# A change to a kernel

A Trainium2 kernel in Tile. Each change is traced through the code before it is run; then its result is given, and at the end why.

## The inputs

From the reference program:

~~~python
D_MODEL = 2048
BATCH = 1
SEQ = 256
DEPTH = 2
N_A_LAYERS = DEPTH // 2
N_B_LAYERS = DEPTH - N_A_LAYERS
SSD_EXPAND = 2
SSD_D_INNER = SSD_EXPAND * D_MODEL
SSD_HEAD_DIM = 64
SSD_N_HEADS = SSD_D_INNER // SSD_HEAD_DIM
SSD_N_GROUPS = 8
SSD_HEADS_PER_GROUP = SSD_N_HEADS // SSD_N_GROUPS
SSD_D_STATE = 128
SSD_CONV_W = 4
SSD_CHUNK = 256
SSD_BC_DIM = SSD_N_GROUPS * SSD_D_STATE
SSD_CONV_DIM = SSD_D_INNER + 2 * SSD_BC_DIM
SSD_IN_DIM = SSD_D_INNER + SSD_CONV_DIM + SSD_N_HEADS
DIL_PATTERNS = ((128, 1), (512, 4), (2048, 16))
DIL_N_GROUPS = len(DIL_PATTERNS)
DIL_HEADS = 8
DIL_HEAD_DIM = 128
DIL_Q_WIDTH = DIL_N_GROUPS * DIL_HEADS * DIL_HEAD_DIM
DIL_OUT_WIDTH = DIL_HEADS * DIL_HEAD_DIM
DIL_IN_DIM = DIL_Q_WIDTH + DIL_OUT_WIDTH
DIL_KV_DIM = 2 * DIL_Q_WIDTH
DIL_BLOCK = 128
DEEPNORM_ALPHA = (2 * DEPTH) ** 0.25
DEEPNORM_BETA = (8 * DEPTH) ** -0.25
LN_EPS = 1e-5
RMS_EPS = 1e-5
kernel_name = "hybrid_yoco_ssd_dilated_alibi_deepnorm"
def setup_inputs(seed: int = 0) -> dict:
    key = jax.random.key(seed)
    ks = jax.random.split(key, 20)
    f32 = jnp.float32
    nA, nB, D = N_A_LAYERS, N_B_LAYERS, D_MODEL
    nrm = lambda k, shp, sc: jax.random.normal(k, shp, f32) * sc
    dt0 = jnp.exp(jax.random.uniform(ks[8], (nA, SSD_N_HEADS), f32,
                                     np.log(1e-3), np.log(1e-1)))
    return {
        "x": nrm(ks[0], (BATCH, SEQ, D), 1.0),
        "c": nrm(ks[1], (BATCH, D), 1.0),
        "ada_w": nrm(ks[2], (DEPTH, D, 3 * D), 0.1 * D ** -0.5),
        "ada_b": nrm(ks[3], (DEPTH, 3 * D), 0.01),
        "ln_g": 1.0 + nrm(ks[4], (DEPTH, D), 0.01),
        "ln_b": nrm(ks[5], (DEPTH, D), 0.01),
        "a_in_w": nrm(ks[6], (nA, D, SSD_IN_DIM), D ** -0.5),
        "a_conv_w": nrm(ks[7], (nA, SSD_CONV_W, SSD_CONV_DIM), SSD_CONV_W ** -0.5),
        "a_conv_b": nrm(ks[9], (nA, SSD_CONV_DIM), 0.01),
        "a_dt_bias": dt0 + jnp.log(-jnp.expm1(-dt0)),
        "a_A_log": jnp.log(jax.random.uniform(ks[10], (nA, SSD_N_HEADS), f32, 1.0, 16.0)),
        "a_D": 1.0 + nrm(ks[11], (nA, SSD_N_HEADS), 0.01),
        "a_norm_g": 1.0 + nrm(ks[12], (nA, SSD_D_INNER), 0.01),
        "a_out_w": nrm(ks[13], (nA, SSD_D_INNER, D), DEEPNORM_BETA * SSD_D_INNER ** -0.5),
        "kv_w": nrm(ks[14], (D, DIL_KV_DIM), D ** -0.5),
        "b_in_w": nrm(ks[15], (nB, D, DIL_IN_DIM), D ** -0.5),
        "b_out_w": nrm(ks[16], (nB, DIL_OUT_WIDTH, D), DEEPNORM_BETA * DIL_OUT_WIDTH ** -0.5),
    }
def setup_inputs(seed=0):
    import zlib
    import numpy as np
    out = dict(_drawn_inputs(seed))
    spreads = {}
    factors = {'ada_b': 6.572, 'ln_g': 4.032, 'ln_b': 3.886, 'a_conv_b': 8.0, 'a_D': 8.0, 'a_norm_g': 8.0}
    for name, (base, spread) in spreads.items():
        noise = np.random.default_rng([zlib.crc32(name.encode()), seed]).standard_normal(out[name].shape)
        drawn = base * np.exp(spread * noise) if base else spread * noise
        out[name] = __import__('jax').numpy.asarray(drawn.astype(out[name].dtype))
    for name, factor in factors.items():
        out[name] = (out[name] * factor).astype(out[name].dtype)
    return out
~~~

## The kernel

This version passes the check below. Parts that the changes do not touch are left out, as marked.

~~~python
import heapq
import random
from contextlib import ExitStack
import numpy as np
import concourse.bass as bass
import concourse.tile as tile
from concourse import mybir
from concourse._compat import with_exitstack
F32 = mybir.dt.float32
F32R = mybir.dt.float32r
I32 = mybir.dt.int32
AF = mybir.ActivationFunctionType
# ... lines 13 to 15 left out
DRAM = bass.MemoryType.DRAM
P = 128
L = 256
D = 2048
KT = D // P
DI = 4096
G = 8
HPG = 8
NH = 64
# ... lines 25 to 38 left out
CI, CC, CB, CT, CM, NCONST = 0, 128, 144, 240, 368, 624
NKEY = 768
WSUB = [("bc", g) for g in (2, 4, 6)]
CD, CA, NBIAS = 0, NKEY, 2 * NKEY
# ... lines 43 to 47 left out
        self.tiles = tiles
# ... lines 49 to 52 left out
def trunk(ctx, tc, xT, x, ada0, crow, par, cst, bias, lnrow, ada, wdt, win, wsub, wout, wkv, wk, wbin, wbout, out):
    nc = tc.nc
    del PINS[:]
    V, S, T = nc.vector, nc.scalar, nc.tensor
    cons = ctx.enter_context(tc.tile_pool(name="cons", bufs=1))
    wp = ctx.enter_context(tc.tile_pool(name="wp", bufs=3))
    act = ctx.enter_context(tc.tile_pool(name="act", bufs=1))
    sm = ctx.enter_context(tc.tile_pool(name="sm", bufs=2))
    dr = ctx.enter_context(tc.tile_pool(name="dr", bufs=2, space=DRAM))
    mm = ctx.enter_context(tc.tile_pool(name="mm", bufs=4, space=PSUM))
    aux = None
    def bcast(dst, src, off=0):
        nc.sync.dma_start(dst, bass.AP(tensor=src.tensor, offset=src.offset + off,
                                       ap=[[0, P], [1, dst.shape[-1]]]))
    cb_ = cons.tile([P, D], F32, name="cb_")
# ... lines 68 to 71 left out
    def pv(name):
        a, b = OFF[name]
        return prm[:, a - NB:b - NB]
    ident = cc[:, CI:CI + 128]
# ... lines 76 to 84 left out
    def load_piece(src, n=1):
        raw = wp.tile([P, 1024], F32, name="raw", bufs=6)
        for c_ in parts(1024, n):
            m = nc.sync.dma_start(raw[:, c_], src[:, c_])
            note("half" if n > 1 else "piece", m)
        return raw
    def split(raw, into=None, n=1):
        hi, lo = into or [wp.tile([P, 1024], F32R, name=n_, bufs=4) for n_ in ("whi", "wlo")]
        for c_ in parts(1024, n):
            a = S.activation(hi[:, c_], raw[:, c_], AF.Copy)
            m = V.tensor_tensor(lo[:, c_], raw[:, c_], hi[:, c_].bitcast(F32), op=ALU.subtract)
            if n > 1:
                note("low", m)
                note("high", a)
        return hi.rearrange("p (k n) -> p k n", k=2), lo.rearrange("p (k n) -> p k n", k=2)
    def stir(to, n, after=None):
# ... lines 101 to 104 left out
    jobs = []
# ... lines 106 to 111 left out
    def cm_piece(src, q, ps, ahi, alo, k0=0, k1=KT, raw=None, n=1):
        hi, lo = split(load_piece(src[q]) if raw is None else raw, n=n)
# ... lines 114 to 126 left out
    def cm_part(part, ps, w, k, kt, both, high, first):
        hi, lo = w
# ... lines 129 to 138 left out
    def cm_wide(src, both, high, rate=(0, 1), k0=0):
        ps = acc_pair()
# ... lines 141 to 147 left out
    def join(ps, dst):
        for n in range(2):
            S.activation(dst[:, n, :], ps[n][:, 1, :], AF.Copy)
            V.tensor_tensor(dst[:, n, :], ps[n][:, 0, :], dst[:, n, :], op=ALU.add)
    def cm_join(src, dst, rate=(0, 1)):
# ... lines 153 to 162 stand in the diff
                h_, l_ = ahi(kt)[:, b * P:b * P + P], alo(kt)[:, b * P:b * P + P]
                begin = T.matmul(ps[b], h_, hi[:, k, :], start=kt == k0, stop=False)
                T.matmul(ps[b], h_, lo[:, k, :], start=False, stop=False)
                end = T.matmul(ps[b], l_, hi[:, k, :], start=False, stop=kt == k1 - 1)
        recent[0] = begin
        return end
    def tm_pair():
        return [mm.tile([P, 512], F32, name="acc") for _ in range(2)]
    def tm_chunk(src, ahi, alo, nk=KT, rate=(0, 1), k0=0, pre=None, keep=()):
        ps = tm_pair()
        n = nk // 2 - len(keep)
        for q in range(k0 // 2, n):
            if pre:
                pre(q)
            tm_piece(src, q, ps, ahi, alo, k0, nk)
            background(*rate)
        held = [(q, split(load_piece(src[q]), into=into)) for q, into in zip(range(n, nk // 2), keep)]
        for b in range(2):
            for q, w in held:
                tm_mults(q, w, ps, ahi, alo, k0, nk, (b,))
        return ps
    def split_act(dst_hi, dst_lo, val, hi_engine=None):
        S.activation(dst_hi, val, AF.Copy)
        V.tensor_tensor(dst_lo, val, dst_hi.bitcast(F32), op=ALU.subtract)
    sm.tile([P, 84], F32, name="pad", bufs=1)
# ... lines 188 to 192 left out
        V.tensor_scalar(sh, v.bitcast(I32), 1, None, op0=ALU.logical_shift_right)
# ... lines 194 to 201 left out
    mod = [cons.tile([P, KT, 3], F32, name=f"mod{i}") for i in range(2)]
    gated = [dr.tile([D], F32, name=f"gated{i}", bufs=1) for i in range(2)]
    adab = cc[:, CB:CT].rearrange("p (i k j) -> p i k j", i=2, j=3)
    def shift(i, kt):
# ... lines 206 to 213 stand in the diff
        return raw
    def ada_parts(layer, kind, ct):
        if layer or kind == "gate" or ct > 1:
            return [slice(0, D)]
# ... lines 218 to 220 left out
    def ada_dot(layer, kind, ct, raw, first=None, rest=None):
        j = KIND.index(kind)
        to = mod[layer][:, ct, j:j + 1]
        cuts = ada_parts(layer, kind, ct)
        n = len(cuts)
        if n == 1:
            V.scalar_tensor_tensor(raw, raw, 1.0, cb_, op0=ALU.mult, op1=ALU.mult, accum_out=to)
            return
        sums = ada_sums(ct, n)
        for i, c_ in enumerate(cuts):
            part = rest[:, j] if ct == 0 and i == 2 else raw[:, c_]
            note(("dot", ct), V.scalar_tensor_tensor(part, part, 1.0, cb_[:, c_], op0=ALU.mult,
                                                     op1=ALU.mult, accum_out=sums[:, j, i:i + 1]))
        if kind == "shift":
            V.tensor_copy(sums[:, :, n], adab[:, 0, ct, 0:2])
            m = mod[0][:, ct, 0:2]
            note(("dot", ct), V.tensor_reduce(m, sums, axis=AX.X, op=ALU.add))
            note(("dot", ct), V.tensor_tensor(m, first[1 - ct][0][:, :, 0], m, op=ALU.add))
    def ada_sums(ct, n):
        return mod[ct][:, :2 * n + 2, 2].rearrange("p (j i) -> p j i", j=2)
# ... lines 241 to 260 stand in the diff
            jobs.pop(0)()
    def high_low():
        t = [act.tile([P, KT // 2, 2, L], F32R, name=f"act{i}") for i in range(2)]
        return Halves(t), Halves([x[:, :, 0, :] for x in t]), Halves([x[:, :, 1, :] for x in t])
    hp, hhi, hlo = high_low()
    with ExitStack() as cA:
        pa = cA.enter_context(tc.tile_pool(name="pa", bufs=1))
        y = [pa.tile([P, 2, 512], F32, name=f"y{g}") for g in range(G)]
        def as_cm(t):
            return t.rearrange("p b n -> p (b n)").rearrange("p (i l) -> p i l", i=4)
        dtT = pa.tile([P, 2, NH], F32, name="dtT")
        vv = pa.tile([P, 128], F32, name="vv")
# ... lines 273 to 288 stand in the diff
                S.activation(acc, ps, AF.Identity, bias=pv("convb")[:, ct:ct + 1], scale=w[:, 3:4])
                for j in (2, 1, 0):
                    o = 3 - j
                    V.scalar_tensor_tensor(acc[:, o:], ps[:, :L - o], w[:, j:j + 1], acc[:, o:],
                                           op0=ALU.mult, op1=ALU.add)
                S.activation(dst, acc, AF.Silu)
            def bc_conv(g, t):
                for i in range(2):
# ... lines 297 to 322 stand in the diff
                return hlo[:, kt, :]
            def product(kind, g, pre=None):
                src, k0, part = begun.get((kind, g), (None, 0, None))
# ... lines 326 to 337 stand in the diff
                    if g not in sz:
                        sz[g] = p0.tile([P, 2, 512], F32, name="sz")
                    for b in range(2):
                        if part is not None:
                            V.tensor_tensor(part[:, b, :], ps[b], part[:, b, :], op=ALU.add)
                        S.activation(sz[g][:, b, :], part[:, b, :] if part is not None else ps[b], AF.Silu)
                    return
                t = []
                for w in range(2):
                    ps = cm_wide(wsub[2 * WSUB.index((kind, g)) + w], hp, hhi, rate=R, k0=k0)
                    for n in range(2):
                        if part is None:
                            t.append(p0.tile([P, L], F32, name="ct", bufs=4))
                            S.activation(t[-1], ps[n][:, 1, :], AF.Copy)
                            V.tensor_tensor(t[-1], ps[n][:, 0, :], t[-1], op=ALU.add)
                        else:
                            t.append(part[:, 2 * w + n, :])
                            for i in range(2):
                                V.tensor_tensor(t[-1], ps[n][:, i, :], t[-1], op=ALU.add)
                bc_conv(g, t)
            with ExitStack() as c0:
                pe = c0.enter_context(tc.tile_pool(name="pe", bufs=2))
                ex = c0.enter_context(tc.tile_pool(name="ex", bufs=4, space=PSUM))
                first = [acc_pair(ex), acc_pair(ex)]
                cols = [(0, kind, kt) for kt in range(KT) for kind in ("scale", "shift")]
                raws, xts, late = [], {}, []
# ... lines 364 to 371 left out
                def h_step():
                    _, kind, kt = cols[h_step.i]
                    raw = raws[h_step.i]
# ... lines 375 to 381 left out
                    if kind == "shift":
# ... lines 383 to 385 left out
                        if kt > 1:
                            S.activation(t, xts[kt // 2][:, kt % 2, :], AF.Identity, bias=shift(0, kt), scale=scale(0, kt))
                            S.activation(hhi[:, kt, :], t, AF.Copy)
                        else:
                            note("hhi", S.activation(hhi[:, kt, :], xts[0][:, kt, :], AF.Identity, bias=shift(0, kt), scale=scale(0, kt)))
                            note(("dot", kt), V.tensor_scalar(t, xts[0][:, kt, :], scale(0, kt), shift(0, kt), op0=ALU.mult, op1=ALU.add))
# ... lines 392 to 404 stand in the diff
                            n = -2 if sum(o[0] == -2 for o in order) == sum(o[0] == -1 for o in order) else -1
                            order.append((n, sum(o[0] == n for o in order), False))
                        else:
# ... lines 408 to 414 stand in the diff
                        k, q, _ = order[len(pieces)]
                        pieces.append(load_piece(source[k][q], 2 if len(pieces) < 4 else 1))
                flat = [t.rearrange("p b n -> p (b n)") for t in (y[6], y[7], szt[1])]
                cw = [[flat[0][:, i * L:i * L + L] for i in range(4)] + [flat[1][:, i * L:i * L + L] for i in (2, 3)],
# ... lines 419 to 464 left out
                def dt_product(raw):
                    raw = raw.rearrange("p (k n) -> p k n", n=NH)
                    pd = mm.tile([P, 2, L], F32, name="acc")
                    w = [wp.tile([P, 1024], F32R, name=n_, bufs=4).rearrange("p (k j n) -> p k j n", j=2, n=NH) for n_ in ("whi", "wlo")]
                    for i in range(2):
                        hi, r = w[i][:, :, 0, :], raw[:, 8 * i:8 * i + 8, :]
# ... lines 471 to 474 left out
                    row = pe.tile([P, L + NH], F32, name="dtrow", bufs=1)
# ... lines 476 to 479 left out
                    pt = mm.tile([P, 2, L], F32, name="acc")[:, 0, :128]
# ... lines 481 to 484 left out
                for i, (k, q, ends) in enumerate(order):
                    fetch_piece()
                    if i == 16:
                        note("later", nc.sync.dma_start(prm, par[:, NB:]))
                    if i == 20:
                        note("later", nc.sync.dma_start(cc[:, CT:], cst[:, CT:]))
# ... lines 491 to 503 stand in the diff
                        del begin[k]
                        for w in range(2):
                            place = part[k][1][:, w, :] if z else part[k][1][:, 2 * w:2 * w + 2, :]
# ... lines 507 to 515 left out
                f, half, low, dots = noted["first"], noted["half"], noted["low"], noted[("dot", 1)]
# ... lines 517 to 523 left out
                line = dot[:2] + dot[3:5] + dot[2:3] + dot[5:] + low[0:4:2] + noted["hlo"][:1] + low[4:5] + dots[:2] + low[6:7] + dots[2:] + \
                    low[1:4:2] + noted["hlo"][1:2] + low[5::2]
                PINS.extend(zip(line[1:], line))
                high, hhis = noted["high"], noted["hhi"]
                PINS.extend([(hhis[0], high[0]), (high[2], hhis[0]), (hhis[1], high[1]), (high[3], hhis[1])] +
# ... lines 529 to 539 stand in the diff
            aT = aT.rearrange("p (b h) -> p b h", b=2)
            V.scalar_tensor_tensor(e, vv, -1.0, vv, op0=ALU.mult, op1=ALU.max)
            S.activation(e, e, AF.Exp, scale=-1.0)
            V.tensor_scalar(s_, e, 2.0, None, op0=ALU.add)
# ... lines 544 to 553 left out
            pc = aux.tile([P, 512], F32, name="aux")[:, :192].rearrange("p (b h) -> p b h", b=3)
# ... lines 555 to 561 left out
            pr = aux.tile([P, 512], F32, name="aux")[:64, :L]
# ... lines 563 to 566 left out
            def stage1(g):
                pcb = aux.tile([P, 512], F32, name="aux")[:, :384].rearrange("p (a n) -> p a n", a=3)
# ... lines 569 to 575 left out
                for w in range(2):
# ... lines 577 to 586 left out
                    V.tensor_tensor(seg.rearrange("p h b n -> p h (b n)"), seg.rearrange("p h b n -> p h (b n)"),
                                    cb[:, 0:2, :].rearrange("p b n -> p (b n)")[:, None, :].to_broadcast([P, 4, L]),
                                    op=ALU.mult)
                    segs.append(seg)
# ... lines 591 to 604 stand in the diff
                ss = sm.tile([P, 2], F32, name="ss")
                po = aux.tile([P, 512], F32, name="aux")
                T.matmul(po, cb[:, 2, :], xo, start=True, stop=True)
                V.tensor_tensor(xo.rearrange("p (h e) -> p h e", h=HPG), po.rearrange("p (h e) -> p h e", h=HPG),
# ... lines 609 to 611 left out
                    py = aux2.tile([P, 512], F32, name="py")
# ... lines 613 to 621 left out
            def stage3(g, rs):
                for b in range(2):
                    S.activation(y[g][:, b, :], y[g][:, b, :], AF.Copy, scale=rs[:, b:b + 1])
            product("z", 0)
# ... lines 626 to 641 stand in the diff
                if q == 2:
                    stage3(G - 2, rs)
# ... lines 644 to 671 stand in the diff
        u = [pu.tile([P, D], F32, name=f"u{b}") for b in range(2)]
        st = [sm.tile([P, 4, 6], F32, name=f"st{b}", bufs=1) for b in range(2)]
        def residual(c, ps, b, gate_, xres, stats):
# ... lines 675 to 683 left out
        def ln_scale(blocks=(0, 1), stats=None, shift_too=True):
# ... lines 685 to 702 left out
        cols1 = [(1, kind, kt) for kt in range(KT) for kind in ("scale", "shift")] + \
                [(1, "gate", kt) for kt in range(KT)]
        for n in range(4):
            ps = tm_chunk(wout[n], lambda kt: yhi[kt // 16][:, kt % 16, :], lambda kt: ylo[kt // 4][:, kt % 4, :],
# ... lines 707 to 713 stand in the diff
            for b in range(2):
                xr = pn.tile([P, 512], F32, name="xr", bufs=2)
                nc.sync.dma_start(xr, x[b * P:b * P + P, c])
# ... lines 717 to 719 left out
        drain()
# ... lines 721 to 732 left out
        def x_tiles(kt, pool, name, blocks=(0, 1)):
            pt = aux.tile([P, 512], F32, name="aux")[:, :P * len(blocks)]
# ... lines 735 to 754 left out
    pb = ctx.enter_context(tc.tile_pool(name="pb", bufs=1, reuse_waits="tile"))
# ... lines 756 to 758 left out
    with ExitStack() as cL:
        pl = cL.enter_context(tc.tile_pool(name="pl", bufs=3, reuse_waits="tile"))
        R = (2, 5)
        blocks = [(wk[6 * hq + 2 * g + w], kk[hq][:, g, 2 * w:2 * w + 2, :])
# ... lines 763 to 767 left out
        def open_block(b):
# ... lines 769 to 772 left out
            for q in range(NOPEN // 2):
                if b == 0:
                    ws.append([split(load_piece(src[q])) for src, _ in values[:2]])
                for ps, (hi, lo) in zip(pss, ws[q]):
                    for k in range(4):
                        low, k = k // 2, k % 2
                        h_, l_ = (t[:, 2 * q + k, b * P:b * P + P] for t in (xhi, xlo))
# ... lines 780 to 784 left out
        pss, ws = [[], []], []
# ... lines 786 to 790 left out
        for q in range(NOPEN // 2, KT // 2):
            for i in range(NOPEN if q == NOPEN // 2 else 2 * q + 4, min(2 * q + 6, KT)):
                x_tiles(i, pl, "xtmp")
            for ps, (src, _) in zip(pss, values):
# ... lines 795 to 802 stand in the diff
            values_out(tm_chunk(src, hx, lx, rate=R), dst)
        drain()
        ada_bias(1, slice(0, KT), slice(0, 2))
        for kt in range(KT):
# ... lines 807 to 810 left out
        for n in range(4):
            cs_ = slice(512 * n, 512 * n + 512)
            lnr = [pl.tile([P, 512], F32, name=f"lnr{i}", bufs=2) for i in range(2)]
            for i in range(2):
                bcast(lnr[i], lnrow, i * D + 512 * n)
            for b in range(2):
                V.tensor_tensor(u[b][:, cs_], u[b][:, cs_], lnr[0], op=ALU.mult)
                V.tensor_tensor(u[b][:, cs_], u[b][:, cs_], lnr[1], op=ALU.add)
# ... lines 819 to 833 stand in the diff
            h = 4 * hq + i
            bi = pc2.tile([P, NKEY], F32, name="bi", bufs=2)
            for g, c in ((1, slice(0, P)), (2, slice(P, 2 * P)), (0, slice(2 * P, NKEY))):
                V.scalar_tensor_tensor(bi[:, c], dmat[:, c], SLOPES[g * H + h], amask[:, c], op0=ALU.mult, op1=ALU.add)
# ... lines 838 to 841 left out
                pq = aux.tile([P, 512], F32, name="aux")
# ... lines 843 to 869 left out
    def z_gate(hq, qq):
        for w in range(2):
            z = qq[:, 1, 2 * w:2 * w + 2, :]
            cm_join(wbin[2 * (6 + hq) + w], z)
            S.activation(z, z, AF.Silu)
        V.tensor_tensor(qq[:, 0], qq[:, 0], qq[:, 1], op=ALU.mult)
    qs = [queries(0)]
# ... lines 877 to 882 stand in the diff
    oglo = pb.tile([P, H, L], F32R, name="vt0")
    for hq in range(2):
        c = slice(4 * hq, 4 * hq + 4)
# ... lines 886 to 899 left out
        ps = tm_chunk(wbout[n], *og, nk=H)
# ... lines 901 to 903 left out
    spare = {"hi": pb.tile([P, 3, 1024], F32R, name="kk1"), "lo": pb.tile([P, 3, 1024], F32R, name="vt1")}
    held = []
    for i in range(8):
        into = [spare[h][:, i, :] if i < 3 else pf.tile([P, 1024], F32R, name=f"{h}{i}") for h in ("hi", "lo")] \
# ... lines 908 to 910 left out
    rows = wp.tile([P, 1024], F32, name="raw", bufs=6)[:, :512]
# ... lines 912 to 917 left out
    ps = [tm_pair() for _ in range(2)]
# ... lines 919 to 939 left out
    po = [(aux if c % 2 else aux2).tile([P, 512], F32, name="aux" if c % 2 else "po") for c in range(4)]
# ... lines 941 to 943 left out
    for po_, c in chunks[-1:] + chunks[:-1]:
        k, c = c.start // 512, slice(c.start % 512, c.start % 512 + c.stop - c.start)
        first = T.matmul(po_, pick[:, k, :], rhi[:, c], start=True, stop=False)
# ... lines 947 to 974 left out
    for _, c in list(a.ap)[1:]:
        n *= c
    return n
# ... lines 978 to 985 stand in the diff
        n = _n(ins[0])
        if "float32r" in str(ins[0].dtype):
            return (n / 2400 + 0.0133 if n < 512 else 0.2268), 0.177 + n / 2400, None, 0
# ... lines 989 to 995 left out
    ps = any(str(a.bass_ap.tensor.space) == bass.MemoryType.PSUM for a in ins + [o])
# ... lines 997 to 1013 left out
def graph(ins):
    nodes, tiles, live, lastpe = [], {}, {}, {}
    for x in ins:
# ... lines 1017 to 1023 stand in the diff
        for a, w in [(a, False) for a in _aps(x.ins)] + [(a, True) for a in _aps(x.outs)]:
            b = a.bass_ap
# ... lines 1026 to 1031 left out
            if psum or str(t.space) == bass.MemoryType.DRAM:
                mask, p0, p1 = 1, 0, 1
            else:
# ... lines 1035 to 1047 left out
                mask, p0, p1 = _masks[key]
# ... lines 1049 to 1079 left out
    nodes, tiles = graph(ins)
    ordinal, bytag = {}, {}
    for t, (tag, rec, first) in tiles.items():
# ... lines 1083 to 1117 left out
    nodes, tiles, bytag, ordinal, rng = build(ins, pools)
# ... lines 1119 to 1125 left out
        a, b, bufs, full, part = rng[tag]
# ... lines 1127 to 1141 left out
    for t, (tag, rec, first) in tiles.items():
# ... lines 1143 to 1145 left out
        nodes[first].allocs = [q for q in nodes[first].allocs if tiles[q][0] in rng]
# ... lines 1147 to 1150 left out
def forward(P, key, hold, penalty=1.3):
    nodes, tiles, bytag, ordinal, rng = P
# ... lines 1153 to 1175 left out
    def release(i):
        v = nodes[i]
        if v.allocs:
            for t in v.allocs:
                waiting[tiles[t][0]][ordinal[t]] = i
# ... lines 1181 to 1202 left out
    def begin(i, t):
# ... lines 1204 to 1225 left out
        for j in v.succ:
            w = nodes[j]
            g = (t + (v.lat + 0.034 if w.pred[i] == 2 and v.e != "PE" else v.occ)) if (v.e == w.e and v.e != "SP") else t if not w.pred[i] else (fin[i] + (sem(w.e) if v.e and w.e else 0.0))
# ... lines 1229 to 1356 left out
    nodes, tiles, bytag, ordinal, rng = P
# ... lines 1358 to 1409 left out
    first = [i for i in range(n) if cnt[i] == 0]
# ... lines 1411 to 1431 left out
    assert all(x is not None for x in r), sum(x is None for x in r)
# ... lines 1433 to 1437 left out
    P = prepare(ins, tc.info.pools, PINS)
# ... lines 1439 to 1500 left out
    z, xs, bb, cc, dt = (w[:, a:b] for a, b in ((0, 4096), (4096, 8192), (8192, 9216), (9216, 10240), (10240, 10304)))
    bc = np.stack([bb.reshape(D, G, P), cc.reshape(D, G, P)], 2).reshape(D, 2048)
    win = _pieces(np.concatenate([bc, xs, z], 1))
# ... lines 1504 to 1529 left out
~~~

## The check

Each version is built for the chip and then run in the instruction-level simulator with its race detector on. The run must end, and the outputs must be finite and agree with the reference within bounds. A version can fail by a data race, a semaphore race, a deadlock, NaN or inf, wrong values, a read of memory that it has not written, or a refusal by the build. The simulator fills memory that was never written with NaN and refuses most reads of bytes that still belong to an earlier tile. Tile gives a tile its slot at its first write; tiles of one tag take their slots in the order in which the code first writes them, while other ready work may be reordered; a deadlock over slots is found when the kernel is built. The race detector takes semaphore waits and drains, with what follows from them, as order. Queue order serves between TensorE's matmuls and transposes, except in the row-tile case below; on another engine it does not order a compute instruction's write after an earlier compute instruction's read, whatever the distance. It also counts as data races, when nothing orders them, two engines on one PSUM bank and 32-partition quadrant, reads included; two matmuls from different row tiles of one tiling mode into one bank and quadrant; and two Pool instructions in which different Q7 cores both read or both write the same 16 partitions, the cores being counted from each operand's start partition. A wait on an engine's compute instruction covers its earlier compute instructions. Most reads of SBUF or PSUM bytes last written under another tensor's name are refused, padding included.

## Change 1, to the kernel above

~~~diff
--- before.py
+++ after.py
@@ -153,10 +153,21 @@
         join(cm_wide(src, xp, xhi, rate), dst)
     def tiles(ps):
         return [ps[n // 2][:, n % 2, :] for n in range(4)]
-    def tm_piece(src, q, ps, ahi, alo, k0=0, k1=KT, raw=None, n=1):
-        tm_mults(q, split(load_piece(src[q]) if raw is None else raw, n=n), ps, ahi, alo, k0, k1, range(2))
-    def tm_mults(q, w, ps, ahi, alo, k0, k1, blocks):
+    def tm_piece(src, q, ps, ahi, alo, k0=0, k1=KT, raw=None, n=1, late=False):
+        tm_mults(q, split(load_piece(src[q]) if raw is None else raw, n=n), ps, ahi, alo, k0, k1, range(2), late)
+    def tm_mults(q, w, ps, ahi, alo, k0, k1, blocks, late=False):
         hi, lo = w
+        if late:
+            for b in blocks:
+                for k in range(4):
+                    low, k = k // 2, k % 2
+                    h_, l_ = (t(2 * q + k)[:, b * P:b * P + P] for t in (ahi, alo))
+                    if low:
+                        T.matmul(ps[b], l_, hi[:, k, :], start=False, stop=k == 1 and 2 * q + 2 == k1)
+                        continue
+                    T.matmul(ps[b], h_, hi[:, k, :], start=2 * q + k == k0, stop=False)
+                    T.matmul(ps[b], h_, lo[:, k, :], start=False, stop=False)
+            return
         for k in range(2):
             kt = 2 * q + k
             for b in blocks:
@@ -206,8 +217,8 @@
         return mod[i][:, kt, 0:1]
     def scale(i, kt):
         return mod[i][:, kt, 1:2]
-    def ada_load(pool, layer, kind, ct):
-        raw = pool.tile([P, D], F32, name="araw", bufs=2)
+    def ada_load(pool, layer, kind, ct, bufs=2):
+        raw = pool.tile([P, D], F32, name="araw", bufs=bufs)
         for c_ in ada_loads(layer, kind, ct):
             m = nc.sync.dma_start(raw[:, c_], ada[layer, KIND.index(kind), ct][:, c_])
             note((kind, ct, layer), m)
@@ -241,20 +252,23 @@
     def ada_bias(layer, kts, kinds):
         m = mod[layer][:, kts, kinds]
         V.tensor_tensor(m, m, adab[:, layer, kts, kinds], op=ALU.add)
-    def gate_out(layer):
-        ada_bias(layer, slice(0, KT), slice(2, 3))
-        pt = aux.tile([P, 512], F32, name="aux")[:KT, :P]
-        T.transpose(pt, mod[layer][:, :, 2], ident)
-        row = sm.tile([KT, P], F32, name="row", bufs=1)
+    def gate_out(layer, k0=0, k1=KT):
+        ada_bias(layer, slice(k0, k1), slice(2, 3))
+        pt = aux.tile([P, 512], F32, name="aux")[:k1 - k0, :P]
+        T.transpose(pt, mod[layer][:, k0:k1, 2], ident)
+        row = sm.tile([KT, P], F32, name="row", bufs=1)[:k1 - k0]
         V.tensor_copy(row, pt)
-        nc.sync.dma_start(gated[layer].rearrange("(k p) -> k p", p=P), row)
-    def queue(pool, cols):
-        loaded = [ada_load(pool, *cols[0])]
+        nc.sync.dma_start(gated[layer].rearrange("(k p) -> k p", p=P)[k0:k1], row)
+    def queue(pool, cols, bufs=2):
+        loaded = [ada_load(pool, *cols[0], bufs=bufs)]
         def step(i):
             raw = loaded.pop(0)
+            if bufs == 1:
+                ada_dot(*cols[i], raw)
             if i + 1 < len(cols):
-                loaded.append(ada_load(pool, *cols[i + 1]))
-            ada_dot(*cols[i], raw)
+                loaded.append(ada_load(pool, *cols[i + 1], bufs=bufs))
+            if bufs == 2:
+                ada_dot(*cols[i], raw)
         jobs.extend(lambda i=i: step(i) for i in range(len(cols)))
     def drain():
         while jobs:
@@ -273,16 +287,31 @@
         cumT = pa.tile([P, 2, NH], F32, name="cumT")
         dec = pa.tile([P, 2, NH], F32, name="dec")
         cumd = dr.tile([64, L], F32, name="cumd", bufs=1)
+        back = [dr.tile([3 + L, 512], F32, name=f"back{i}", bufs=1) for i in range(2)]
+        def mod4(t):
+            return t.rearrange("p (r j) -> p r j", r=4)
+        def y_tiles(g):
+            for j in range(0, 4, 2):
+                pt = aux.tile([P, 512], F32, name="aux").rearrange("p (i l) -> p i l", i=2)
+                for i in range(2):
+                    for b in range(2):
+                        T.transpose(pt[:, i, b * P:b * P + P], y[g][:, b, (j + i) * P:(j + i) * P + P], ident)
+                for i in range(2):
+                    ct = 4 * g + j + i
+                    w, hi = pv("normg")[:, ct:ct + 1], mod4(yhi[g // 4][:, ct % 16, :])
+                    t = pt[:, i, :].rearrange("p (j r) -> p r j", r=4)
+                    S.activation(hi, t, AF.Copy, scale=w)
+                    V.scalar_tensor_tensor(mod4(ylo[g][:, j + i, :]), t, w, hi.bitcast(F32), op0=ALU.mult, op1=ALU.subtract)
         with ExitStack() as cS:
             wp1 = cS.enter_context(tc.tile_pool(name="wp1", bufs=2))
             p0 = cS.enter_context(tc.tile_pool(name="p0", bufs=2))
             szt = [p0.tile([P, 2, 512], F32, name="sz") for _ in range(2)]
             begun = {("z", 0): (win[12], 6, szt[0]), ("z", 1): (win[13], 4, szt[1]),
-                     ("xs", 1): (win[5], 4, y[1]), ("bc", 2): (win[1], 4, as_cm(y[2])),
+                     ("xs", 1): (win[5], 4, y[1]), ("bc", 2): (win[1], 4, as_cm(pa.tile([P, 2, 512], F32, name="spare"))),
                      ("z", 2): (win[14], 14, y[3]), ("bc", 4): (win[2], 12, as_cm(y[5])), ("z", 4): (win[16], 6, y[6]),
-                     ("z", 3): (win[15], 12, y[4]), ("z", 6): (win[18], 10, p0.tile([P, 2, 512], F32, name="z6", bufs=1)),
+                     ("z", 3): (win[15], 12, y[4]), ("xs", 2): (win[6], 10, y[2]),
                      ("z", 5): (win[17], 8, y[7])}
-            bc, sz = {}, dict(enumerate(szt))
+            xs, bc, sz = {}, {}, dict(enumerate(szt))
             def conv(ps, ct, dst):
                 w = pv("convw")[:, 4 * ct:4 * ct + 4]
                 acc = p0.tile([P, L], F32, name="cacc", bufs=3)
@@ -297,26 +326,34 @@
                     bc[g + i] = p0.tile([P, 2, L], F32, name="bcm", bufs=3)
                     conv(t[2 * i], 32 + g + i, bc[g + i][:, 0, :])
                     conv(t[2 * i + 1], 40 + g + i, bc[g + i][:, 1, :])
-            def xs_conv(g, ps):
-                w = p0.tile([P, 4, 512], F32, name="crow", bufs=1)
-                rows = crow.offset + g * 5 * 512
-                nc.sync.dma_start(w, bass.AP(tensor=crow.tensor, offset=rows, ap=[[0, P], [512, 4], [1, 512]]))
-                taps = []
+            def xs_conv(g, t):
+                xs[g] = p0.tile([P, 4, L], F32, name="xs", bufs=1)
+                for i in range(4):
+                    conv(t[i], 4 * g + i, xs[g][:, i, :])
+            def x_conv(g, ps, part):
+                x_, d = y[g], back[g % 2]
+                w = px.tile([P, 5, 512], F32, name="crow", bufs=1)
+                nc.sync.dma_start(w, bass.AP(tensor=crow.tensor, offset=crow.offset + g * 5 * 512,
+                                             ap=[[0, P], [512, 5], [1, 512]]))
                 for b in range(2):
-                    taps.append([p0.tile([P, 512], F32, name=f"tap{j}", bufs=2) for j in range(3)])
-                    for j in range(3):
-                        V.tensor_tensor(taps[b][j], ps[b], w[:, j, :], op=ALU.mult)
-                    V.tensor_tensor(y[g][:, b, :], ps[b], w[:, 3, :], op=ALU.mult)
-                def add(dst, src):
-                    nc.gpsimd.dma_start(dst, src, accum_op=ALU.add)
-                for b in range(2):
-                    for j in (2, 1, 0):
-                        o = 3 - j
-                        add(y[g][o:, b, :], taps[b][j][:P - o])
-                        if b:
-                            add(y[g][:o, b, :], taps[0][j][P - o:])
-                    add(y[g][:, b, :], bass.AP(tensor=crow.tensor, offset=rows + 4 * 512, ap=[[0, P], [1, 512]]))
-                S.activation(y[g], y[g], AF.Silu)
+                    if part is not None:
+                        V.tensor_tensor(x_[:, b, :], ps[b], x_[:, b, :], op=ALU.add)
+                    else:
+                        S.activation(x_[:, b, :], ps[b], AF.Copy)
+                def rows(o):
+                    return bass.AP(tensor=d.tensor, offset=d.offset + o * 512, ap=[[512, P], [P * 512, 2], [1, 512]])
+                def times(t, j):
+                    V.tensor_tensor(t, t, w[:, j:j + 1, :].to_broadcast([P, 2, 512]), op=ALU.mult)
+                nc.sync.dma_start(rows(3), x_)
+                moved = [px.tile([P, 2, 512], F32, name=f"moved{j}", bufs=1) for j in range(3)]
+                for j in (2, 1, 0):
+                    nc.sync.dma_start(moved[j], rows(j))
+                times(x_, 3)
+                V.tensor_tensor(x_, x_, w[:, 4:5, :].to_broadcast([P, 2, 512]), op=ALU.add)
+                for j in (2, 1, 0):
+                    times(moved[j], j)
+                    V.tensor_tensor(x_, x_, moved[j], op=ALU.add)
+                S.activation(x_, x_, AF.Silu)
             def hh_(kt):
                 return hhi[:, kt, :]
             def hl_(kt):
@@ -326,12 +363,7 @@
                 if src is None:
                     src = win[{"bc": g // 2, "xs": 4 + g, "z": 12 + g}[kind]]
                 if kind == "xs":
-                    ps = tm_chunk(src, hh_, hl_, rate=R, k0=k0)
-                    if part is not None:
-                        for b in range(2):
-                            V.tensor_tensor(part[:, b, :], ps[b], part[:, b, :], op=ALU.add)
-                        ps = [part[:, b, :] for b in range(2)]
-                    xs_conv(g, ps)
+                    x_conv(g, tm_chunk(src, hh_, hl_, rate=R, k0=k0), part)
                     return
                 if kind == "z":
                     ps = tm_chunk(src, hh_, hl_, rate=R, k0=k0, pre=pre)
@@ -392,13 +424,13 @@
                         late.append(lambda: note("hlo", V.tensor_tensor(hlo[:, kt, :], t, hhi[:, kt, :].bitcast(F32),
                                                                         op=ALU.subtract)))
                 h_step.i = 0
-                names = "z0 z1 x1 b2 z2 b4 z4 z3 z6 z5".split()
+                names = "z0 z1 x1 b2 z2 b4 z4 z3 x2 z5".split()
                 part = {n: p[1:] for n, p in zip(names, begun.values())}
                 two = "h"
                 order = []
                 for row in ("b4:0. z3:0. h h z1:0. z0:0. z2:0. b2:0 x1:0", "b2:1. x1:1. z1:1. z4:0 z4:1 h h",
-                            "z4:2. z0:1 z0:2. z5:0 h h", "z5:1 z5:2 z5:3. z6:0 z6:1 h h",
-                            "z6:2 z6:3 z6:4. b4:1 b4:2 h h", "b4:3 b4:4 b4:5. z3:1 z3:2 h h",
+                            "z4:2. z0:1 z0:2. z5:0 h h", "z5:1 z5:2 z5:3. x2:0 x2:1 h h",
+                            "x2:2 x2:3 x2:4. b4:1 b4:2 h h", "b4:3 b4:4 b4:5. z3:1 z3:2 h h",
                             "z3:3 z3:4 z3:5. z2:1 z2:2 h h", "h h z2:3 z2:4 z2:5 z2:6."):
                     for w in row.split():
                         if w == two:
@@ -408,7 +440,7 @@
                             order.append((w[:2], int(w[3]), w[-1] == "."))
                 order[-5:-5] = [("dt", 0, False)]
                 source = {"dt": wdt, -2: win[0], -1: win[4], **{n: p[0] for n, p in zip(names, begun.values())}}
-                pss = {-2: first[0], -1: [t.rearrange("p a l -> p (a l)") for t in first[1]]}
+                pss = {-2: first[0], -1: first[1]}
                 pieces = []
                 def fetch_piece():
                     if len(pieces) < len(order):
@@ -491,13 +523,13 @@
                     if k == "dt":
                         dt_product(pieces[i])
                         continue
-                    z = k == -1 or str(k)[0] in "zx"
+                    z = str(k)[0] in "zx"
                     if k in part and k not in begin:
                         begin[k] = 2 * q
                         pss[k] = tm_pair() if z else acc_pair()
                     k0, k1 = (begin[k], 2 * q + 2 if ends else KT) if k in part else (0, KT)
                     if z:
-                        tm_piece(source[k], q, pss[k], hh_, hl_, k0=k0, k1=k1, raw=pieces[i], n=2 if i < 4 else 1)
+                        tm_piece(source[k], q, pss[k], hh_, hl_, k0=k0, k1=k1, raw=pieces[i], n=2 if i < 4 else 1, late=i < 16)
                     else:
                         cm_piece(source[k], q, pss[k], hhi, hlo, k0=k0, k1=k1, raw=pieces[i], n=2 if i < 4 else 1)
                     if ends:
@@ -529,11 +561,15 @@
                             [(m, hhis[0]) for m in noted["cb"][3:]])
                 PINS.extend((m, noted["hlo"][4], 0) for m in noted["later"])
                 bc_conv(0, tiles(first[0]))
-                xs_conv(0, pss[-1])
+                xs_conv(0, tiles(first[1]))
             aux = cS.enter_context(tc.tile_pool(name="aux", bufs=2, space=PSUM, reuse_waits="tile"))
             aux2 = cS.enter_context(tc.tile_pool(name="aux2", bufs=2, space=PSUM, reuse_waits="tile"))
             px = pe = cS.enter_context(tc.tile_pool(name="px", bufs=2, reuse_waits="tile"))
-            R = (1, 5)
+            R = (1, 8)
+            none = px.tile([P, 512], F32, name="xo", bufs=1)
+            V.memset(none[:3], 0.0)
+            for d in back:
+                nc.sync.dma_start(d[:3, :], none[:3])
             scratch = wp1.tile([P, D], F32, name="araw")
             e, s_, q_, aT = (scratch[:, 128 * i:128 * i + 128] for i in range(4))
             ea, cumr = scratch[:, 512:576], scratch[:64, 768:1024]
@@ -591,14 +627,19 @@
                 xd = px.tile([P, 2, 512], F32, name="xd", bufs=1)
                 xo = px.tile([P, 512], F32, name="xo", bufs=1)
                 of = slice(g * HPG, (g + 1) * HPG)
+                def by_head(to, of_, factor):
+                    V.tensor_tensor(to.rearrange("p (h e) -> p h e", h=HPG), of_.rearrange("p (h e) -> p h e", h=HPG),
+                                    factor[:, :, None].to_broadcast([P, HPG, 64]), op=ALU.mult)
                 for b in range(2):
-                    heads = y[g][:, b, :].rearrange("p (h e) -> p h e", h=HPG)
+                    x_ = y[g][:, b, :]
+                    if g == 0:
+                        x_ = aux.tile([P, 512], F32, name="aux")
+                        for i in range(4):
+                            T.transpose(x_[:, i * P:i * P + P], xs[g][:, i, b * P:b * P + P], ident)
                     if b == 0:
-                        V.tensor_tensor(xo.rearrange("p (h e) -> p h e", h=HPG), heads,
-                                        dec[:, 0, of, None].to_broadcast([P, HPG, 64]), op=ALU.mult)
-                    V.tensor_tensor(xd[:, b, :].rearrange("p (h e) -> p h e", h=HPG), heads,
-                                    dtT[:, b, of, None].to_broadcast([P, HPG, 64]), op=ALU.mult)
-                    V.tensor_tensor(heads, heads, dskip[:, of, None].to_broadcast([P, HPG, 64]), op=ALU.mult)
+                        by_head(xo, x_, dec[:, 0, of])
+                    by_head(xd[:, b, :], x_, dtT[:, b, of])
+                    by_head(y[g][:, b, :], x_, dskip[:, of])
                 return segs, xd, cb, xo
             dskip = pv("dsk")
             def stage2(g, segs, xd, cb, xo):
@@ -626,16 +667,18 @@
             rs = None
             for g in range(G - 1):
                 if g == 1:
-                    queue(wp1, [(0, "gate", kt) for kt in range(KT)])
-                    jobs.append(lambda: gate_out(0))
+                    queue(wp1, [(0, "gate", kt) for kt in range(KT // 2)])
+                    jobs.append(lambda: gate_out(0, 0, KT // 2))
+                if g == 6:
+                    drain()
                 if g % 2 == 1:
                     product("bc", g + 1)
-                product("xs", g + 1)
+                product(*(("xs", g + 1) if g < G - 2 else ("z", G - 2)))
                 if rs is not None:
                     stage3(g - 1, rs)
                 st1 = stage1(g)
                 if g < G - 2:
-                    product("z", g + 1)
+                    product(*(("z", g + 1) if g < G - 3 else ("xs", G - 1)))
                 rs = stage2(g, *st1)
             st1 = []
             def last_scores(q):
@@ -644,28 +687,14 @@
                     st1.extend(stage1(G - 1))
             product("z", G - 1, last_scores)
             drain()
+            yhi = [act.tile([P, KT, L], F32R, name=f"act{i}") for i in range(2)]
+            ylo = {0: pa.tile([P, 4, L], F32R, name="spare")}
+            y_tiles(0)
             stage3(G - 1, stage2(G - 1, *st1))
         aux = ctx.enter_context(tc.tile_pool(name="auxb", bufs=2, space=PSUM, reuse_waits="tile"))
         pn = cA.enter_context(tc.tile_pool(name="pn", bufs=1, reuse_waits="tile"))
-        yhi = [act.tile([P, KT, L], F32R, name=f"act{i}") for i in range(2)]
-        ylo = {g: pn.tile([P, 4, L], F32R, name=f"ylo{g}") for g in (0, 1, 2, 3, 4, 7, 5, 6)}
-        def mod4(t):
-            return t.rearrange("p (r j) -> p r j", r=4)
-        def y_tiles(g):
-            for j in range(0, 4, 2):
-                pt = aux.tile([P, 512], F32, name="aux").rearrange("p (i l) -> p i l", i=2)
-                for i in range(2):
-                    for b in range(2):
-                        T.transpose(pt[:, i, b * P:b * P + P], y[g][:, b, (j + i) * P:(j + i) * P + P], ident)
-                for i in range(2):
-                    ct = 4 * g + j + i
-                    w, hi = pv("normg")[:, ct:ct + 1], mod4(yhi[g // 4][:, ct % 16, :])
-                    t = pt[:, i, :].rearrange("p (j r) -> p r j", r=4)
-                    S.activation(hi, t, AF.Copy, scale=w)
-                    V.scalar_tensor_tensor(mod4(ylo[g][:, j + i, :]), t, w, hi.bitcast(F32), op0=ALU.mult, op1=ALU.subtract)
+        ylo.update((g, pn.tile([P, 4, L], F32R, name=f"ylo{g}")) for g in (1, 2, 3, 4, 7, 5, 6))
         def y_ahead(q):
-            if q == 0:
-                y_tiles(0)
             if q % 2 == 0 and q // 2 + 1 < G:
                 y_tiles(q // 2 + 1)
         pu = ctx.enter_context(tc.tile_pool(name="pu", bufs=1, side="right"))
@@ -707,7 +736,9 @@
                           nk=2 * KT, rate=(1, 3) if n else (0, 1), pre=None if n else y_ahead,
                           keep=[[pa.tile([P, 1024], F32R, name=f"y{2 * i + j}") for j in range(2)] for i in range(HELD)] if n == 3 else ())
             if n == 0:
-                queue(pn, cols1[:16])
+                queue(pn, [(0, "gate", kt) for kt in range(KT // 2, KT)])
+                jobs.append(lambda: gate_out(0, KT // 2))
+                queue(pn, cols1[:8])
             gt = pn.tile([P, 512], F32, name="gt")
             bcast(gt, gated[0], 512 * n)
             c = slice(512 * n, 512 * n + 512)
@@ -795,8 +826,7 @@
                 tm_piece(src, q, ps, hx, lx)
         for ps, (_, dst) in zip(pss, values):
             values_out(ps, dst)
-        queue(pl, cols1[16:])
-        jobs.append(lambda: gate_out(1))
+        queue(pl, cols1[8:2 * KT])
         for src, dst in blocks:
             cm_join(src, dst, rate=R)
         for src, dst in values[2:]:
@@ -819,15 +849,18 @@
     cQ = ctx.enter_context(ExitStack())
     pc2 = cQ.enter_context(tc.tile_pool(name="pc2", bufs=2))
     aux2 = ctx.enter_context(tc.tile_pool(name="aux3", bufs=2, space=PSUM))
-    bs = cb_[:, :NBIAS]
+    bs = pc2.tile([P, NBIAS], F32, name="bs", bufs=1)
     nc.sync.dma_start(bs, bias)
     dmat, amask = bs[:, CD:CD + NKEY], bs[:, CA:CA + NKEY]
     R = (0, 1)
+    queue(pc2, cols1[2 * KT:], bufs=1)
+    jobs.append(lambda: gate_out(1))
+    R = (1, 3)
     def queries(hq):
         qq = pc2.tile([P, 12, L], F32, name="qq").rearrange("p (g i) l -> p g i l", g=NG)
         for g in range(NG):
             for w in range(2):
-                cm_join(wbin[2 * (2 * g + hq) + w], qq[:, g, 2 * w:2 * w + 2, :])
+                cm_join(wbin[2 * (2 * g + hq) + w], qq[:, g, 2 * w:2 * w + 2, :], rate=R)
         return qq
     def attend(hq, qq):
         for i in range(4):
@@ -877,6 +910,7 @@
     attend(0, qs[0])
     qs.append(queries(1))
     attend(1, qs[1])
+    drain()
     for hq in range(2):
         z_gate(hq, qs[hq])
     oghi = pb.tile([P, H, L], F32R, name="kk0")
@@ -978,8 +1012,6 @@
 def price(x, e):
     outs, ins = _aps(x.outs), _aps(x.ins)
     o = outs[0]
-    if e == "Pool" and "DMA" in type(x).__name__:
-        return 1.0, 3.2, None, 0
     if e == "SP":
         return 0.36, 3.0 if str(o.bass_ap.tensor.space) == bass.MemoryType.DRAM and hasattr(o.bass_ap.tensor, "tag") else 0.0, None, _n(o) * list(o.ap)[0][1] * 4
     if e == "PE":
@@ -1017,7 +1049,7 @@
         if type(x).__name__ == "BassTilePoolBoundary":
             continue
         v = Node()
-        v.i, v.e = len(nodes), str(x.engine).split(".")[1]
+        v.i, v.e = len(nodes), "SP" if "DMA" in type(x).__name__ else str(x.engine).split(".")[1]
         v.occ, v.lat, v.tab, v.nb = price(x, v.e)
         v.pred, v.succ, v.allocs, v.frees = {}, [], [], []
         nodes.append(v)
~~~

### Trace

1. Hunks in order.
- `tm_piece`/`tm_mults`: new `late` path, same PSUM pair, different matmul order.
- `ada_load`, `gate_out`, `queue`: `bufs` parameter; gate output may be done on a range of k; with `bufs=1` the dot precedes the next load.
- `back`: two DRAM tiles [259,512]. `mod4` and `y_tiles` move up.
- `begun`: ("bc",2) goes to a new `pa` tag `spare`; z6 is replaced by ("xs",2) in `y[2]`.
- `xs_conv` becomes channel-major for group 0; `x_conv` goes through DRAM for the other groups. The accumulating Pool DMAs go away.
- Order table: z6 becomes x2. `pss[-1]` becomes an `acc_pair`; `z` excludes -1; `late=i < 16`.
- `R = (1, 8)`; `none` zeroes three rows of each `back`.
- `stage1`: `by_head`, with transposes for g == 0.
- Main loop: xs 7 and z 6 trade places; gate jobs are halved.
- `y_tiles(0)` runs before the last `stage2`, and `ylo[0]` takes tag `spare`.
- Later queues: layer-0 gates 8..15 in `pn`, layer-1 gates in `pc2`, `bs` leaves `cb_`, a new `drain()`.
- Scheduler: any DMA counts as "SP".

2. Late matmuls. For q=0, k0=0: k=0 gives `start=True` on the h·hi matmul; k=1 gives start False; loop values 2 and 3 give low=1 with k=0 and 1, using l·hi. `low, k = k // 2, k % 2` evaluates its right side first. Stop is set at k=1 when `2 * q + 2 == k1`. All six products per block remain, with one start per bank. For a middle piece, z1:1, k0 is 0 and q is 1, so no start is issued. `recent[0]` and the return value are dropped; `tm_piece` never returned a value. The users of `recent` are left out. Sums are unchanged.

3. Early order. `names` has ten entries: z0 z1 x1 b2 z2 b4 z4 z3 x2 z5. `begun` in order is z0, z1, x1, b2, z2, b4, z4, z3, x2, z5. The zip aligns. x2 runs q=0..4, ten k-tiles, and its stored k0 is 10, so `product("xs", 2)` continues at q=5 of `win[6]`, which is 4+2. For k=-1, `str(k)[0]` is "-", so `cm_piece` is used, as for -2, on `first[1]`, an `acc_pair(ex)`; `xs_conv(0, tiles(first[1]))` reads the four halves as `bc_conv` does. The inner lines of `cm_piece` are left out, but the call has the same shape as the -2 call.

4. Is any partial sum in y overwritten early? y[3] holds z2, consumed by `product("z", 2)` at g=1; x_conv(3) runs at g=2. y[4] (z3) is consumed at g=2 and rewritten at g=3. y[5] (b4) is read at g=3 by bc 4 and rewritten at g=4. y[6] (z4) is read at g=3 and rewritten at g=5. y[7] (z5) is read at g=4; xs 7 runs at g=5 after stage1(5). y[2] holds x2 itself and b2 sits in `spare`. Each read precedes its overwrite.

5. Trip list. g=0: xs1, z1. g=1: bc2, xs2, z2. g=4: xs5, z5. g=5: bc6, xs6, then xs7. g=6: z6 before stage1/stage2(6). Then z7, with stage1(7) at q=2. z6 has no `begun` entry, so the source is `win[18]`, k0 is 0 and a fresh `sz` is used. Tag `sz` has two slots; sz[4] and sz[5] belong to stage2(4) and stage2(5), traced before sz[7] could be needed. Every xs and z is produced once, before use.

6. Convolution through DRAM. `rows(o)` has strides [512,P],[P*512,2],[1,512]: element (p,b) is row o+128b+p. The write at o=3 covers rows 3..258, the last of 259. The read at j=0 covers 0..255 and at j=2 covers 2..257. So `moved[j]` holds token t+j-3, which is lag 3-j, as the old `o = 3 - j` had. Rows 0..2 come from `nc.sync.dma_start(d[:3, :], none[:3])`, traced before the first x_conv at g=0, and `V.memset(none[:3], 0.0)` writes exactly those bytes. `w` loads five rows, the fifth being the bias added earlier from `rows + 4 * 512`. Numerically equal.

7. Could a `moved` read overtake the store? The Trainium skill's DMA page says two DMAs on one queue are not ordered, so the completion semaphore must be waited on. Tile tracks accesses and generates the semaphores; the hand-built AP names `d.tensor`, the same form by which `bcast` reads the DRAM tile `gated` after its DMA write. The x_ store followed by `times(x_, 3)` is a tracked read-then-write on a tile. Reuse of `back[g % 2]` two groups later is a tracked write after read. The printed scheduler line uses `mask, p0, p1 = 1, 0, 1` for DRAM, so any two accesses of one DRAM tensor share the mask. Ordered.

8. `none` shares tag `xo`, bufs=1. Its first write is before stage1(0)'s `xo`, and its release needs only the two small DMAs. crow and moved have one slot each, and x_conv calls are sequential. No cycle over slots.

9. stage1(0): x_ is a full bank, four fp32 transposes of 128 columns from `xs[0]`, channels on partitions, giving tokens by channels. Each `by_head` has one PSUM tensor and one SBUF tensor, so the one-PSUM-input limit of VectorE holds. y[0] is written first here by the `dskip` product, both b. For g>0 the in-place y[g] product comes after xo and xd have read it. The lambda-free closure names `px`, `dskip`, `aux` are bound before the calls. Legal.

10. `y_tiles(0)` before stage2(7): y[0] was finished by stage3(0) at g=1. `yhi[0]` takes act0; its former readers, the z7 matmuls, are all traced, and jobs are drained. `ylo[0]` needs `spare`: 4096 bytes per partition in both shapes, last read by bc 2. `aux` is the cS pool at that moment. Later `y_ahead(0)` does group 1, q=2 group 2, q=12 group 7; piece q needs group q//2. Covered.

11. Gate halves. `drain()` at g==6 completes gates 0..7 and `gate_out(0, 0, 8)`, so elements 0..1023 of `gated[0]` exist for n=0 and n=1. Does n=2 (1024..1535) read unwritten DRAM? After n=0 the jobs are eight dots, then gate_out(0, 8). The bcast for n=2 comes after chunks n=1 and n=2, 16 pieces each at rate (1,3). `background` is left out; read as one job per three pieces, 32 calls give ten jobs, and the ninth falls at call 27. Written in time. The transpose gives pt [8,128], row [8,128], DMA slice [8:16]: shapes agree.

12. Layer 1. cols1 holds 32 scale/shift entries, then 16 gates. [:8], [8:32], [32:] partition it; the first two are drained before `ada_bias(1, ..., slice(0, 2))`. `cb_` must survive until the gate dots, and `bs` now has its own tile. With one slot, each dot precedes the next load into it. The 17 jobs are queued before queries, and `drain()` leaves none before z_gate. The reader of `gated[1]` is left out; no printed line reads it earlier.

13. Space. During cS: p0 loses 4+8+12 KiB and gains 4; px gains 10+12; pa gains 4: net 6 KiB. In the attention phase pc2 gains 6+8 KiB. The tiles of segs, probabilities and parameters are left out, so neither total can be formed. This stays an open risk for a refusal.

14. Scheduler: with the accumulating Pool DMAs gone, the price branch has no user; printed DMAs are issued by `nc.sync`, so "SP" matches their engine.

15. Weighing. No certain fault was found. The riskiest new access is the n=2 broadcast of `gated[0]`, closed by the nine jobs against ten at rate (1,3); next is the DRAM round trip, closed by Tile's tracked store and reads on `d.tensor`. Remaining doubt lies in SBUF space and the left-out pin and background lines. The forecast is a pass.

Verdict before the run: it passes the check (chance of passing: 72 in 100).

### Result

The version passed the check. It also gave the right result on a Trainium2 chip.

## Why change 1 passed

A near version produced NaN or inf:

~~~text
NonfiniteError: st0_4884 has 1024 nonfinite elements, 33.33333333333333%
~~~

From that version to this one (the hunks that bear on the fault; 9 others are left out):

~~~diff
--- before.py
+++ after.py
@@ -834,9 +850,9 @@
     pc2 = cQ.enter_context(tc.tile_pool(name="pc2", bufs=2))
     aux2 = ctx.enter_context(tc.tile_pool(name="aux3", bufs=2, space=PSUM))
-    bs = cb_[:, :NBIAS]
+    bs = pc2.tile([P, NBIAS], F32, name="bs", bufs=1)
     nc.sync.dma_start(bs, bias)
     dmat, amask = bs[:, CD:CD + NKEY], bs[:, CA:CA + NKEY]
     R = (0, 1)
-    queue(pc2, cols1[2 * KT:])
+    queue(pc2, cols1[2 * KT:], bufs=1)
     jobs.append(lambda: gate_out(1))
     R = (1, 3)
~~~

The easiest break is the vector `cb_` under the postponed layer-1 gate dots. For a gate, `ada_dot` multiplies the whole `araw` tile by all 2048 columns of `cb_`. The change moves `cols1[2 * KT:]`, 16 gates, behind `nc.sync.dma_start(bs, bias)`. `bs = pc2.tile([P, NBIAS], F32, name="bs", bufs=1)` keeps that load out of `cb_`.

The near version has the late queue but `bs = cb_[:, :NBIAS]`. NBIAS is 1536, so the bias tables replace three quarters of `cb_` before the dots, which are ordered after the load and take distance and mask values as the conditioning vector. This rule comes from the code: Tile orders these conflicting accesses to `cb_` in program order with its semaphores, which makes it a clean overwrite, so no race appears.

The message fits. `st0` is [128,4,6], 3072 elements; 1024 is 8 per partition. Likely these are the two variance terms in each of four chunks, squares overflowing after a huge but finite gate; the mask's values, the statistics lines and the use of `st0` in the last normalisation are left out.

Before change 1 the same alias was safe: the gates ran in `queue(pl, cols1[16:])` and `drain()` came before the load. `bufs=1` only makes the added `araw` one slot, the dot preceding the next load.

The trace in hindsight. Step 12 decided it: "`cb_` must survive until the gate dots, and `bs` now has its own tile". Step 15 left that access out and ranked the `gated[0]` broadcast first.

Step 2 is false on z1:1. The entry `z1:0.` ends its group and `del begin[k]` clears it, so z1:1 opens a fresh pair with k0 = 2, and its first matmul in each block has `start=True`. A piece that does continue an open group is x1:1, with k0 = 0 and no start. The step's conclusion that the sums are unchanged still holds, because the old path set `start` by the same k0.

Recounted: 9 jobs against 32 calls in step 11, 17 jobs in step 12, and 6 KiB net and 14 KiB in step 13.

Step 11's rate rests on the left-out `background`; step 3 on the inside of `cm_piece`; step 13 on unprinted tiles. The pass settles the space question and the timing of the second gate half for this build, and the chip run gave the right result.

To carry over. When queued work is moved later, check every operand it reads, not only its output: a buffer that was free for reuse after the old drain, such as `cb_` under the bias tables, may now be overwritten first with no race to report it.
